# A change to a kernel

A Trainium2 kernel in raw Bass. Each change is traced through the code before it is run; then its result is given, and at the end why.

## The inputs

From the reference program:

~~~python
D_MODEL = 1024
BATCH = 1
SEQ = 1024
DEPTH = 2
DEC_BATCH = 8
DEC_SEQ = 8
PAST_LEN = 256
PAGE_SIZE = 128
N_A_LAYERS = DEPTH // 2
N_B_LAYERS = DEPTH - N_A_LAYERS
D_FF = 4 * D_MODEL
EPS = 1e-6
A_HEADS = 8
A_DK = D_MODEL // A_HEADS
A_DV = D_MODEL // A_HEADS
A_QK_W = A_HEADS * A_DK
A_V_W = A_HEADS * A_DV
A_CONV = 4
A_CHUNK = 64
A_CONV_W = 2 * A_QK_W + A_V_W
A_IN_W = A_CONV_W + A_V_W + 2 * A_HEADS
B_HEADS = 8
B_HD = D_MODEL // (2 * B_HEADS)
B_QK_W = B_HEADS * 2 * B_HD
B_V_W = B_HEADS * 2 * B_HD
ROPE_THETA = 500000.0
ROT_DIM = B_HD // 4
Q_BLOCK = 128
kernel_name = "yoco_gdn_diffattn_step"
~~~

The reference program's inputs, by name, type and shape:

~~~text
x_prompt: float32 [1, 1024, 1024]
x_sample: float32 [8, 8, 1024]
cache_k: float32 [20, 128, 8, 2, 64]
cache_v: float32 [20, 128, 8, 128]
page_table: int32 [8, 2]
state_delta: float32 [1, 8, 8, 128, 128]
state_conv: float32 [1, 8, 3, 3072]
ln_mix: float32 [2, 1024]
ln_mlp: float32 [2, 1024]
w_up: float32 [2, 1024, 4096]
w_down: float32 [2, 4096, 1024]
w_in_a: float32 [1, 1024, 4112]
conv_a: float32 [1, 4, 3072]
a_log: float32 [1, 8]
dt_bias: float32 [1, 8]
o_norm_a: float32 [1, 128]
w_out_a: float32 [1, 1024, 1024]
ln_kv: float32 [1024]
w_kv: float32 [1024, 2048]
k_norm: float32 [64]
w_q_b: float32 [1, 1024, 1024]
q_norm_b: float32 [1, 64]
lam_q1: float32 [1, 64]
lam_k1: float32 [1, 64]
lam_q2: float32 [1, 64]
lam_k2: float32 [1, 64]
subln_b: float32 [1, 128]
w_out_b: float32 [1, 1024, 1024]
~~~

## The kernel

This version passes the check below. Parts that the changes do not touch are left out, as marked.

~~~python
import math
import numpy as np
import concourse.bass as bass
from concourse import mybir
F32 = mybir.dt.float32
F32R = mybir.dt.float32r
BF16 = mybir.dt.bfloat16
I32 = mybir.dt.int32
ALU = mybir.AluOpType
ACT = mybir.ActivationFunctionType
AX = mybir.AxisListType
ds = bass.ds
P = 128
# ... lines 14 to 16 left out
NB, NQ = 8, 8
NS = NB * NQ
# ... lines 19 to 28 left out
U = SEQ // P + 1
UW = U * P
# ... lines 31 to 42 left out
def causal_mask():
    j, i = np.arange(P)[:, None], np.arange(P)[None, :]
    prompt = (i >= j).astype(np.float32)
    sample = ((i >= j) & (i // NQ == j // NQ)).astype(np.float32)
# ... lines 47 to 55 left out
def rope_tables():
    pos = np.concatenate([np.arange(SEQ), np.tile(PAST + np.arange(NQ), NB), np.zeros(TP - T)]).astype(np.float32)
# ... lines 58 to 67 left out
        self.sem, self.per = nc.alloc_semaphore(name), per
    def at(self, i, k=None):
# ... lines 70 to 80 left out
def program(nc, x_prompt, x_sample, cache_k, cache_v, page_table, state_delta, state_conv,
# ... lines 82 to 87 left out
    class Region:
        def __init__(self, at):
            self.at = at
        def tensor(self, name, shape, dt=F32):
            size = int(np.prod(shape[1:])) * (2 if dt == BF16 else 4)
            t = nc.alloc_sbuf_tensor_at(name, shape, dt, offset=base + self.at)
            self.at += (size + 31) // 32 * 32
            assert self.at <= top, (name, self.at, top)
            return t
    mem = Region(0)
# ... lines 98 to 115 left out
    PS = nc.alloc_psum_tensor("ps", [P, 8, 512], F32)
# ... lines 117 to 134 left out
    def hi_slab(act, s):
        act.wait_ge(w_scaled.sem, w_scaled.at(s.n))
        act.wait_ge(w_used.sem, w_used.at(s.n - 2))
        nc.scalar.activation(WH[s.slot][:, :, :], RAW[s.slot][:, :, :], ACT.Copy).then_inc(w_hi.sem, 1)
# ... lines 139 to 142 left out
    def slab_products(s, bank, xh, xl, ks, chunks, cols=None, first=True, last=True):
# ... lines 144 to 157 left out
    mem = Region(work_at)
# ... lines 159 to 168 left out
    keep = Region(top - 12288)
# ... lines 170 to 200 left out
    def start_sync(sp):
# ... lines 202 to 205 left out
        for t in range(U):
            if t == 4:
# ... lines 208 to 223 left out
                const(BM[:, :], np.repeat(np.eye(NB, dtype=np.float32), NQ, 0), "c_batch")
# ... lines 225 to 242 left out
                sum_bcast(pe, t - 1)
        sum_bcast(pe, U - 1)
        pe.wait_ge(r_in, 16 * N_ROWS)
        nc.tensor.transpose(PS[:, 3, 0:44], PROWS[:, :], IDENT[0:44, 0:44]).then_inc(s_tr.sem, 1)
        pe.wait_ge(s_cp.sem, s_cp.at(0))
        nc.tensor.transpose(PS[:, 3, 0:96], CROWS[:, :], IDENT[0:96, 0:96]).then_inc(s_tr.sem, 1)
        pe.wait_ge(l_dv.sem, l_dv.at(4))
        pe.wait_ge(s_cp.sem, s_cp.at(1))
        nc.tensor.matmul(PS[:, 3, 0:2], ONES[0:1, :], LSC[:, 4:6], start=True, stop=True).then_inc(l_pe.sem, 1)
        pe.wait_ge(t_lo.sem, t_lo.at(U - 1))
        for r in range(24):
            mm = nc.tensor.transpose(PS[:, 4 + r // 12, (r % 12) * 24:(r % 12) * 24 + 24],
                                     SROWS[:, r * P:(r + 1) * P], IDENT[0:24, 0:24])
        mm.then_inc(s_tr.sem, 1)
    def sum_bcast(pe, t):
        pe.wait_ge(t_dg.sem, t_dg.at(t))
        w = tile_width(t)
        nc.tensor.matmul(PS[:, t // 4, (t % 4) * P:(t % 4) * P + w], ONES[0:w, :], DIAG[t % 2][0:w, 0:w],
                         start=True, stop=True).then_inc(t_bc.sem, 1)
    def exp_ln_set():
        nc.scalar.preload_act_table_set("natural_log_exp_and_others")
    def start_scalar(act):
        exp_ln_set()
        for t in range(U):
            w = tile_width(t)
            act.wait_ge(x_in[t % 4], 16 * (t // 4 + 1))
            if t == 0:
                act.wait_ge(pads.sem, pads.at(0))
            act.wait_ge(t_ss.sem, t_ss.at(t - 1))
            nc.scalar.activation(SQ0[0:w, :], XIN[t % 4][0:w, :], ACT.Square,
                                 accum_out=SSC[0:w, t:t + 1]).then_inc(t_ss.sem, 1)
            act.wait_ge(t_tr.sem, t_tr.at(t))
            b = 4 + 2 * (t % 2)
            for half in range(2):
                ins = nc.scalar.activation(XH[:, 4 * half:4 * half + 4, t * P:t * P + w],
                                           PS[:, b + half, :].rearrange("p (k c) -> p k c", k=4)[:, :, 0:w], ACT.Copy)
            ins.then_inc(t_hi.sem, 1)
        act.wait_ge(s_tr.sem, s_tr.at(0))
        nc.scalar.activation(PAR[:, :], PS[:, 3, 0:44], ACT.Copy).then_inc(s_cp.sem, 1)
        act.wait_ge(s_tr.sem, s_tr.at(1))
        nc.scalar.activation(CW[:, :, :, :].rearrange("p a b c -> p (a b c)"), PS[:, 3, 0:96], ACT.Copy).then_inc(s_cp.sem, 1)
        act.wait_ge(l_dv.sem, l_dv.at(1))
        nc.scalar.activation(LSC[:, 2:4], LSC[:, 0:2], ACT.Exp).then_inc(l_ac.sem, 1)
        act.wait_ge(l_pe.sem, l_pe.at(0))
        nc.scalar.activation(LAM[:, :], PS[:, 3, 0:2], ACT.Copy).then_inc(s_cp.sem, 1)
        act.wait_ge(s_tr.sem, s_tr.at(2))
        nc.scalar.activation(SCT[:, :, :, :, :].rearrange("p s h b w -> p (s h b w)").rearrange("p (k c) -> p k c", k=2),
                             PS[:, 4:6, 0:288], ACT.Copy).then_inc(s_cp.sem, 1)
    def start_vector(dve):
        nc.vector.memset(XH[:, :, T:TP].bitcast(F32), 0.0)
        nc.vector.memset(XL[:, :, T:TP].bitcast(F32), 0.0)
        nc.vector.memset(MIX[:, :, T:TP], 0.0)
        nc.vector.memset(RSTD[:, T:TP], 0.0)
        nc.vector.memset(PS[:, 2:4, WIDTH[2]:GRP], 0.0)
        nc.vector.memset(SSC[:, :], 0.0).then_inc(pads.sem, 1)
        dve.wait_ge(c_in, 16 * N_CONST)
        for t in range(U):
            w = tile_width(t)
            dve.wait_ge(t_ss.sem, t_ss.at(t))
            dve.wait_ge(t_bc.sem, t_bc.at(t - 2))
            nc.vector.tensor_scalar(DIAG[t % 2][0:w, 0:w], IDENT[0:w, 0:w], SSC[0:w, t:t + 1], None,
                                    ALU.mult).then_inc(t_dg.sem, 1)
            dve.wait_ge(t_hi.sem, t_hi.at(t))
            b = 4 + 2 * (t % 2)
            for half in range(2):
                c = (slice(None), slice(4 * half, 4 * half + 4), slice(t * P, t * P + w))
                ins = nc.vector.tensor_tensor(XL[c], PS[:, b + half, :].rearrange("p (k c) -> p k c", k=4)[:, :, 0:w],
                                              XH[c].bitcast(F32), ALU.subtract)
            ins.then_inc(t_lo.sem, 1)
        dve.wait_ge(r_in, 16 * N_ROWS)
        nc.vector.tensor_tensor(LPROD[:, :, :], LROW[:, :, 0, :], LROW[:, :, 1, :], ALU.mult).then_inc(l_dv.sem, 1)
        dve.wait_ge(l_dv.sem, l_dv.at(0))
        nc.vector.tensor_reduce(LSC[:, 0:2], LPROD[:, :, :], AX.X, ALU.add).then_inc(l_dv.sem, 1)
        dve.wait_ge(l_ac.sem, l_ac.at(0))
        nc.vector.tensor_tensor(LSC[:, 6:7], LSC[:, 3:4], LSC[:, 2:3], ALU.subtract).then_inc(l_dv.sem, 1)
        dve.wait_ge(l_dv.sem, l_dv.at(2))
        for c, sign in ((4, 1.0), (5, -1.0)):
            nc.vector.tensor_scalar(LSC[:, c:c + 1], LSC[:, 6:7], -LAM_INIT, sign, ALU.add, ALU.mult).then_inc(l_dv.sem, 1)
    mem = Region(work_at)
    RP = [mem.tensor(f"conv_in_prompt{i}", [P, TAPS - 1 + SEQ]) for i in range(2)]
# ... lines 323 to 329 stand in the diff
    a_at = mem.at
    AT = mem.tensor("level_t", [P, 3, U, HB])
    a_t = mem.at
    TU = mem.tensor("inverse_pair", [P, 2, U, HB])
    a_u = mem.at
    UI = mem.tensor("inverse_t", [P, U, P])
    a_y = mem.at
    YY = mem.tensor("half_product", [P, U, HB])
    mem.at = a_y + UW * 4
    ATT = mem.tensor("attn_t", [P, U, P])
    a_k = mem.at
    KB = mem.tensor("k_scaled", [P, U, P])
    KD = mem.tensor("k_decayed", [P, U, P])
    VB = mem.tensor("v_scaled", [P, U, P])
    UU = [mem.tensor(f"u{i}", [P, P]) for i in range(2)]
    ST = [mem.tensor(f"state{i}", [P, P]) for i in range(2)]
    U8T = mem.tensor("u_sample_t", [P, P])
    OR = MIX[:, H - 1, :]
    U8 = mem.tensor("u_sample", [NS, P])
# ... lines 349 to 355 stand in the diff
    RN = Region(a_k).tensor("head_rstd", [P, TP])
    mem = Region(a_lt)
    WBR = mem.tensor("w_ba_raw", [P, KC, P])
    WBH = mem.tensor("w_ba_hi", [P, KC, P], F32R)
    WBL = mem.tensor("w_ba_lo", [P, KC, P], F32R)
    BAF = mem.tensor("ba_features", [P, TP])
    BA = mem.tensor("ba", [P, U, 16])
    GT = [mem.tensor(f"gate{i}", [P, H, U]) for i in range(4)]
    ADT = mem.tensor("a_log_dt", [P, 2, H])
    GZ = mem.tensor("g_by_batch", [P, H, NB])
    BO8 = mem.tensor("batch_ones", [P, P])
    BMF = mem.tensor("batch_mask_full", [P, NB])
    gp = nc.alloc_semaphore("gate_in")
    g_pool = Steps(nc, "gate_pool")
    g_pe = Steps(nc, "gate_pe")
    g_act = Steps(nc, "gate_scalar")
    g_dve = Steps(nc, "gate_vector")
    g_bf = Steps(nc, "gate_features")
    def gates_sync(sp):
        sp.wait_ge(t_dg.sem, t_dg.at(U - 1))
        sp.wait_ge(s_cp.sem, s_cp.at(3))
        end = 4 * D + 2 * H
        sp.dma_start(WBR[:, :, :], w_in_a[0, :, end - P:end].rearrange("(k p) c -> p k c", p=P)).then_inc(gp, 16)
        sp.dma_start(ADT[:, 0, :], a_log[0, :].partition_broadcast(P)).then_inc(gp, 16)
        sp.dma_start(ADT[:, 1, :], dt_bias[0, :].partition_broadcast(P)).then_inc(gp, 16)
        bo = np.kron(np.eye(P // NQ), np.ones((NQ, NQ))).astype(np.float32)
        sp.dma_start(BO8[:, :], nc.inline_tensor(bo, "c_batch_ones").ap()).then_inc(gp, 16)
        bm = np.zeros((P, NB), np.float32)
        bm[:NS] = np.repeat(np.eye(NB, dtype=np.float32), NQ, 0)
        sp.dma_start(BMF[:, :], nc.inline_tensor(bm, "c_batch_mask").ap()).then_inc(gp, 16)
    def gates_gpsimd(pool):
        pool.wait_ge(s_cp.sem, s_cp.at(0))
        pool.wait_ge(gp, 80)
        nc.gpsimd.tensor_tensor(WBR[:, :, :], WBR[:, :, :],
                                gain(G_MIX0).unsqueeze(2).to_broadcast([P, KC, P]), ALU.mult).then_inc(g_pool.sem, 1)
    def gates_tensor(pe):
        pe.wait_ge(g_dve.sem, g_dve.at(0))
        pe.wait_ge(t_lo.sem, t_lo.at(U - 1))
        pe.wait_ge(s_cp.sem, s_cp.at(3))
        for k in range(KC):
            for t, (w, x) in enumerate(((WBH, XH), (WBH, XL), (WBL, XH))):
                for g in range(3):
                    mm = nc.tensor.matmul(PS[:, 4 + g, 0:WIDTH[g]], w[:, k, :], x[:, k, g * GRP:g * GRP + WIDTH[g]],
                                          start=(k == 0 and t == 0), stop=(k == KC - 1 and t == 2))
        mm.then_inc(g_pe.sem, 1)
        pe.wait_ge(g_bf.sem, g_bf.at(0))
        pe.wait_ge(n_ln.sem, n_ln.at(1))
        for u in range(U):
            w = tile_width(u)
            mm = nc.tensor.transpose(PS[0:w, u // 3, (u % 3) * P:(u % 3 + 1) * P], BAF[:, u * P:u * P + w],
                                     IDENT[:, :])
        mm.then_inc(g_pe.sem, 1)
        pe.wait_ge(g_dve.sem, g_dve.at(10))
        for u in range(U):
            nc.tensor.matmul(PS[:, 5, u * H:(u + 1) * H], INC[:, 0 if u < U - 1 else 3, :], HSA[:, :, 0, u],
                             start=True, stop=True)
        for u in range(U):
            nc.tensor.matmul(PS[:, 6, u * H:(u + 1) * H], ONES[:, :] if u < U - 1 else BO8[:, :], HSA[:, :, 0, u],
                             start=True, stop=True)
        pe.wait_ge(g_dve.sem, g_dve.at(11))
        nc.tensor.matmul(PS[:, 7, 0:H * NB], ONES[:, :], GZ[:, :, :].rearrange("p h b -> p (h b)"),
                         start=True, stop=True).then_inc(g_pe.sem, 1)
    def gates_scalar(act):
        act.wait_ge(g_pool.sem, g_pool.at(0))
        nc.scalar.activation(WBH[:, :, :], WBR[:, :, :], ACT.Copy).then_inc(g_act.sem, 1)
        act.wait_ge(t_bc.sem, t_bc.at(U - 1))
        nc.scalar.activation(RSTD[:, 0:SEQ].rearrange("p (a c) -> p a c", a=2), PS[:, 0:2, :], ACT.Ln,
                             scale=1.0 / D, bias=EPS).then_inc(n_ln.sem, 1)
        nc.scalar.activation(RSTD[:, SEQ:T], PS[:, 2, 0:NS], ACT.Ln, scale=1.0 / D, bias=EPS).then_inc(n_ln.sem, 1)
        act.wait_ge(n_ln.sem, n_ln.at(1))
        nc.scalar.activation(RSTD[:, 0:T], RSTD[:, 0:T], ACT.Exp, scale=-0.5).then_inc(n_rs.sem, 1)
        act.wait_ge(g_dve.sem, g_dve.at(4))
        nc.scalar.activation(GT[0][:, :, :], GT[0][:, :, :], ACT.Exp, scale=-1.0).then_inc(g_act.sem, 1)
        nc.scalar.activation(GT[2][:, :, :], GT[1][:, :, :], ACT.Abs).then_inc(g_act.sem, 1)
        act.wait_ge(g_act.sem, g_act.at(2))
        nc.scalar.activation(GT[2][:, :, :], GT[2][:, :, :], ACT.Exp, scale=-1.0).then_inc(g_act.sem, 1)
        act.wait_ge(g_act.sem, g_act.at(3))
        nc.scalar.activation(GT[2][:, :, :], GT[2][:, :, :], ACT.Ln, bias=1.0).then_inc(g_act.sem, 1)
        nc.scalar.activation(ADT[:, 0, :], ADT[:, 0, :], ACT.Exp).then_inc(g_act.sem, 1)
        act.wait_ge(g_dve.sem, g_dve.at(13))
# ... lines 436 to 442 left out
    def gates_vector(dve):
# ... lines 444 to 485 left out
        for i in range(3):
            nc.vector.memset(QKV[i][:, T:UW], 0.0)
        step(nc.vector.memset(QD[:, T:UW], 0.0))
# ... lines 489 to 529 left out
    d_uc = Steps(nc, "u_copied", U + 1)
# ... lines 531 to 557 left out
    def delta_sync(sp, h, g):
# ... lines 559 to 561 left out
        if h is not None:
            sp.wait_ge(d_at.sem, d_at.at(h))
            sp.wait_ge(d_py.sem, d_py.at(h))
            sp.dma_start(SB8[:, :, :], state_delta[0, :, ds(h, 1), :, :].rearrange("b a k v -> k (a b) v")
# ... lines 566 to 568 left out
        if h is not None:
# ... lines 570 to 572 left out
            sp.dma_start(delta_sample[0, :, ds(h, 1), :, :].rearrange("b a k v -> k (a b) v"), SB8[:, :, :]).then_inc(d_so, 16)
# ... lines 574 to 630 left out
    def delta_levels_tensor(pe, h):
        def half(r):
            L, G = r // 3 + 1, r % 3
            if L < LV - 1:
                pe.wait_ge(d_at.sem, d_at.at(h, 3 * L + G + 1))
            if L == 1:
                pe.wait_ge(d_t0.sem, d_t0.at(h, G + 1))
                pe.wait_ge(d_sc.sem, d_sc.at(h, G + 1))
                pe.wait_ge(d_vk.sem, d_vk.at(h, G + 1))
            else:
                pe.wait_ge(d_tu.sem, d_tu.at(h, r - 2))
                pe.wait_ge(d_yc.sem, d_yc.at(h, r - 2))
            pe.sem_inc(d_go, 1)
            for x in range(level_units(L, G)):
                u = 3 * G + x
                if L == LV - 1:
                    mm = nc.tensor.matmul(PS[HB:P, G, hcols(x)], LX[:, u, :], TI[0:HB, u, :], start=True, stop=True)
                    continue
                for v in range(2):
                    q = half_rows(v)
                    mm = nc.tensor.matmul(PS[q, G, hcols(x)], AT[q, L % 3, u, :], TI[q, u, :], start=True, stop=True)
            mm.then_inc(d_py.sem, 1)
        def join(r):
            L, G = r // 3 + 1, r % 3
            pe.wait_ge(d_yc.sem, d_yc.at(h, r + 1))
            if r >= 2:
                pe.wait_ge(d_tu.sem, d_tu.at(h, r - 1))
            else:
                pe.wait_ge(d_sc.sem, d_sc.at(h))
            if L == 1:
                pe.wait_ge(d_u0.sem, d_u0.at(h, G + 1))
            pe.sem_inc(d_go, 1)
            for x in range(level_units(L, G)):
                u = 3 * G + x
                if L == LV - 1:
                    mm = nc.tensor.matmul(PS[0:HB, 3 + r % 2, hcols(x)], YY[HB:P, u, :], UC[HB:P, u, :],
                                          start=True, stop=True)
                    continue
                for v in range(2):
                    q = half_rows(v)
                    nc.tensor.matmul(PS[q, 3 + r % 2, hcols(x)], UC[q, u, :], YY[q, u, :], start=True, stop=True)
                for v in range(2):
                    q = half_rows(v)
                    mm = nc.tensor.matmul(PS[q, 3 + r % 2, hcols(3 + x)], YY[q, u, :], UC[q, u, :], start=True, stop=True)
            mm.then_inc(d_pz.sem, 1)
        for r in range(NR):
            half(r)
            if r >= 1:
                join(r - 1)
        join(NR - 1)
        for G in range(NG):
            pe.wait_ge(d_yc.sem, d_yc.at(h))
            pe.wait_ge(d_tu.sem, d_tu.at(h, NR - 2 + G))
            pe.wait_ge(d_dc.sem, d_dc.at(h, G + 1))
            for x in range(3):
                u = 3 * G + x
                mm = nc.tensor.matmul(PS[:, G, cols(x)], KB[:, u, :], UI[:, u, :], start=True, stop=True)
            mm.then_inc(d_pw.sem, 1)
    def scan_u(pe, h, t):
        if t == 0:
            pe.wait_ge(d_tu.sem, d_tu.at(h))
            pe.wait_ge(d_wc.sem, d_wc.at(h))
        else:
            pe.wait_ge(d_uc.sem, d_uc.at(h, t))
            pe.wait_ge(d_st.sem, d_st.at(h, t))
        nc_last = nc.tensor.matmul(PS[:, 3, 0:P], UI[:, t, :], VB[:, t, :], start=True, stop=(t == 0))
        if t > 0:
            nc_last = nc.tensor.matmul(PS[:, 3, 0:P], WT[:, t, :], ST[t % 2][:, :], start=False, stop=True)
        nc_last.then_inc(d_pu.sem, 1)
    def scan_o(pe, h, t):
        if t == 0:
            pe.wait_ge(d_am.sem, d_am.at(h))
        pe.wait_ge(d_uc.sem, d_uc.at(h, t + 1))
        if t > 0:
            pe.wait_ge(d_oc.sem, d_oc.at(h, t))
        if t > 0:
            nc.tensor.matmul(PS[:, 4, 0:P], ST[t % 2][:, :], QD[:, cols(t)], start=True, stop=False)
        nc.tensor.matmul(PS[:, 4, 0:P], UU[t % 2][:, :], ATT[:, t, :], start=(t == 0), stop=True).then_inc(d_po.sem, 1)
        nc.tensor.matmul(PS[:, 5, 0:P], KD[:, t, :], UU[t % 2][:, :], start=True, stop=True).then_inc(d_ps.sem, 1)
    def scan_sample_u(pe, h):
# ... lines 711 to 721 stand in the diff
        last = U - 1
# ... lines 723 to 732 stand in the diff
        mm.then_inc(d_po.sem, 1)
    def scan_sample_state(pe, h):
        last = U - 1
        pe.wait_ge(d_uz.sem, d_uz.at(h))
        pe.wait_ge(d_st.sem, d_st.at(h, U - 1))
        for half in range(2):
            mm = nc.tensor.matmul(PS[:, 5 - half, :], KD[0:NS, last, :], UZ[:, 4 * half:4 * half + 4, :],
                                  start=True, stop=True)
        mm.then_inc(d_ps.sem, 1)
    def first_products(pe, n):
        for b in range(3):
            pe.wait_ge(a_ev.sem, a_ev.at(n.n, b + 1) - 4)
            for t, (w, x) in enumerate(((WH, XH), (WH, XL), (WL, XH))):
                nc.tensor.matmul(PS[:, b, 0:GRP], w[n.slot][:, 0, :], x[:, 0, b * GRP:(b + 1) * GRP],
                                 start=t == 0, stop=False)
    def delta_window_tensor(pe, h, g):
        for s in range(4):
            if g is not None:
                n = in_slab(g, s)
                pe.wait_ge(w_lo.sem, w_lo.at(n.n))
                if s == 0:
                    pe.wait_ge(n_ln.sem, n_ln.at(1))
                    if h is not None:
                        pe.wait_ge(d_wc.sem, d_wc.at(h))
                        pe.wait_ge(a_ev.sem, a_ev.at(n.n - 1))
            for k in range(KC):
                if h is not None and s < 2:
                    if k % 2 == 0:
                        scan_u(pe, h, 4 * s + k // 2)
                    else:
                        scan_o(pe, h, 4 * s + k // 2)
                if h is not None and s == 2:
                    if k == 0:
                        scan_sample_u(pe, h)
                    elif k == 1:
                        scan_sample_o(pe, h)
                    elif k == 5:
                        scan_sample_state(pe, h)
                if g is not None and s == 2 and 2 <= k < 5:
                    pe_norm(pe, q_pe, q_sq, q_ln, 2 * g, k - 2)
                if h is not None and s == 3 and 1 <= k < 4:
                    pe_norm(pe, o_pe, o_sq, o_ln, h, k - 1)
                if g is not None and s == 3 and k == 4:
                    tail_tensor(pe, h, g)
                if g is not None and s == 3 and k >= 5:
                    if k == 6:
                        pe.wait_ge(a_tc.sem, a_tc.at(g))
                    pe_norm(pe, q_pe, q_sq, q_ln, 2 * g + 1, k - 5)
                if g is not None and s > 0 and k == 0:
                    first_products(pe, n)
                elif g is not None:
                    mm = slab_products(n, 0, XH, XL, [k], KC)
            if g is not None:
                mm.then_inc(w_used.sem, 1)
    def tail_tensor(pe, h, g):
        pe.wait_ge(a_ev.sem, a_ev.at(4 * g + 2))
        if h is None:
            pe.wait_ge(q_ln.sem, q_ln.at(2 * g, 3))
        else:
            pe.wait_ge(o_ln.sem, o_ln.at(h, 3))
        for s in range(3):
            mm = nc.tensor.transpose(PS[0:27, 7, cols(s)], TAIL[:, s, :], IDENT[:, :])
        mm.then_inc(a_tp.sem, 1)
    def act_norm(act, sq, pe_s, ln, i, src, scale):
        nc.scalar.activation(SQ[:, :], src, ACT.Square).then_inc(sq.sem, 1)
        for c in range(3):
            act.wait_ge(pe_s.sem, pe_s.at(i, c + 1))
            nc.scalar.activation(RN[:, c * GRP:(c + 1) * GRP], PS[:, 6 + c % 2, 0:GRP], ACT.Ln,
                                 scale=scale, bias=EPS).then_inc(ln.sem, 1)
        act.wait_ge(ln.sem, ln.at(i, 3))
        nc.scalar.activation(RN[:, :], RN[:, :], ACT.Exp, scale=-0.5).then_inc(ln.sem, 1)
    def silu(act, g, s, more=False):
        if s < 3:
            act.wait_ge(a_cv.sem, a_cv.at(3 * g + s))
            nc.scalar.activation(QKV[s][:, 0:T], QKV[s][:, 0:T], ACT.Silu).then_inc(a_si.sem, 1)
        else:
            act.wait_ge(a_ev.sem, a_ev.at(4 * g + 3))
            nc.scalar.activation(ZS[:, :], ZS[:, :], ACT.Silu).then_inc(a_si.sem, 1)
        if not more:
            exp_ln_set()
    def delta_main_scalar(act, h, slab):
        act.wait_ge(d_pu.sem, d_pu.at(h, 0))
        for G in range(NG):
            act.wait_ge(d_df.sem, d_df.at(h, G + 1))
            for x in range(3):
                u = 3 * G + x
                ins = nc.scalar.activation(DB[:, cols(u)], DT[:, cols(u)], ACT.Exp, bias=HS[:, 0, u:u + 1])
            ins.then_inc(d_ex.sem, 1)
            c = slice(G * GW, (G + 1) * GW)
            act.wait_ge(d_ex.sem, d_ex.at(h, 2 * G + 1))
            nc.scalar.activation(DT[:, c], DT[:, c], ACT.Exp).then_inc(d_ex.sem, 1)
        for G in range(NG):
            act.wait_ge(d_pg.sem, d_pg.at(h, G + 1))
            nc.scalar.activation(QD[:, G * GW:(G + 1) * GW], PS[:, G, 0:GW], ACT.Exp).then_inc(d_ec.sem, 1)
        for G in range(NG):
            act.wait_ge(d_tk.sem, d_tk.at(h, G + 1))
            if G == 0:
                act.wait_ge(o_mu.sem, o_mu.at(h, 0))
            nc.scalar.activation(g3(VB, G), b3(VT_BANK[G]), ACT.Copy)
            act.wait_ge(d_sc.sem, d_sc.at(h, G + 1))
            for x in range(3):
                u = 3 * G + x
                ins = nc.scalar.activation(KD[:, u, :], PS[:, G, cols(x)], ACT.Copy, scale=HS[:, 4, u:u + 1])
            ins.then_inc(d_vk.sem, 1)
        for r in range(NR):
            L, G = r // 3 + 1, r % 3
            n = level_units(L, G)
            if r == 10:
                hi_slab(act, slab)
            act.wait_ge(d_py.sem, d_py.at(h, r + 1))
            if L == 1:
                act.wait_ge(d_kk.sem, d_kk.at(h))
            else:
                act.wait_ge(d_pz.sem, d_pz.at(h, r - 2))
            rows = slice(0, P) if L < LV - 1 else half_rows(1)
            nc.scalar.activation(gc(YY, G, n)[rows], PS[rows, G, 0:n * HB], ACT.Copy).then_inc(d_yc.sem, 1)
            if L == LV - 1:
                for v in range(2):
                    q = half_rows(v)
                    ins = nc.scalar.activation(g3(UI, G)[q, :, hcols(v)], UC[q, 3 * G:3 * G + 3, :], ACT.Copy)
                ins.then_inc(d_dc.sem, 1)
        for G in range(NG):
            act.wait_ge(d_pw.sem, d_pw.at(h, G + 1))
            act.wait_ge(d_py.sem, d_py.at(h))
            nc.scalar.activation(g3(WT, G), b3(G), ACT.Copy, scale=-1.0).then_inc(d_wc.sem, 1)
    def u_scalar(act, h, t):
        act.wait_ge(d_pu.sem, d_pu.at(h, t + 1))
        if t < U - 1:
            if t >= 2:
                act.wait_ge(d_ps.sem, d_ps.at(h, t - 1))
            else:
# ... lines 864 to 870 stand in the diff
        act.wait_ge(d_po.sem, d_po.at(h, t + 1))
        if t == 0:
            act.wait_ge(o_mu.sem, o_mu.at(h, 0))
        w = tile_width(t)
        nc.scalar.activation(OR[:, t * P:t * P + w],
                             PS[:, 4 if t < U - 1 else 3, 0:w], ACT.Copy).then_inc(d_oc.sem, 1)
    def delta_window_scalar(act, h, g):
        for s in range(4):
            for x in range(4):
                if x == 1 and g is not None and s < 3:
                    hi_slab(act, in_slab(g, s + 1))
                if h is not None and (s < 2 or (s == 2 and x == 0)):
                    u_scalar(act, h, 4 * s + x)
                    o_scalar(act, h, 4 * s + x)
                if x == 2 and g is not None and s == 1:
                    silu(act, g, 0)
            if g is not None and s == 2:
                act.wait_ge(a_si.sem, a_si.at(4 * g + 0))
                if h is not None:
                    act.wait_ge(d_at.sem, d_at.at(h))
                    act.wait_ge(d_py.sem, d_py.at(h))
                    act.wait_ge(q_mu.sem, q_mu.at(2 * h + 1))
                    act.wait_ge(d_pw.sem, d_pw.at(h))
                act_norm(act, q_sq, q_pe, q_ln, 2 * g, QKV[0][:, 0:TP], 1.0)
                silu(act, g, 1)
            if s == 3:
                if h is not None:
                    act.wait_ge(d_oc.sem, d_oc.at(h))
                    if g is not None:
                        act.wait_ge(q_mu.sem, q_mu.at(2 * g))
                    else:
                        act.wait_ge(d_py.sem, d_py.at(h))
                        act.wait_ge(d_pw.sem, d_pw.at(h))
                    act_norm(act, o_sq, o_pe, o_ln, h, OR[:, :], 1.0 / DH)
                if g is not None:
                    act.wait_ge(a_tp.sem, a_tp.at(g))
                    act.wait_ge(a_to, 32 * g)
                    nc.scalar.activation(TAILT[:, :, :].rearrange("p s c -> p (s c)"), PS[0:27, 7, 0:GW],
                                         ACT.Copy).then_inc(a_tc.sem, 1)
                    act.wait_ge(a_si.sem, a_si.at(4 * g + 1))
                    if h is not None:
                        act.wait_ge(o_mu.sem, o_mu.at(h, 1))
                    else:
                        act.wait_ge(q_mu.sem, q_mu.at(2 * g))
                    act_norm(act, q_sq, q_pe, q_ln, 2 * g + 1, QKV[1][:, 0:TP], 1.0)
                    silu(act, g, 2, more=True)
                    silu(act, g, 3)
    def bc(col, n=P):
        return col.unsqueeze(2).to_broadcast([P, col.shape[1], n])
    def delta_main_vector(dve, h, slab):
        dve.wait_ge(d_pu.sem, d_pu.at(h, 0))
        def differences(G):
            dve.wait_ge(d_pg.sem, d_pg.at(h, G + 1))
            for x in range(3):
                u = 3 * G + x
                ins = nc.vector.tensor_scalar(DT[:, cols(u)], PS[:, G, cols(x)], HS[:, 2, u:u + 1], 0.0,
                                              ALU.subtract, ALU.min)
            ins.then_inc(d_df.sem, 1)
        differences(0)
        differences(1)
        dve.wait_ge(d_so, 32 * h)
        for G in range(NG):
            dve.wait_ge(d_kk.sem, d_kk.at(h, G + 1))
            dve.wait_ge(d_ex.sem, d_ex.at(h, 2 * G + 2))
            kk = b3(KK_BANK[G])
            for v in range(2):
                q = half_rows(v)
                nc.vector.tensor_tensor(g3(LT, G)[q], kk[q, :, hcols(v)], w3(DB, G)[q, :, hcols(v)], ALU.mult)
            q = half_rows(0)
            nc.vector.scalar_tensor_tensor(g3(LX, G), kk[q, :, hcols(1)], -1.0, w3(DB, G)[q, :, hcols(1)], ALU.mult,
                                           ALU.mult).then_inc(d_lt.sem, 1)
            nc.vector.tensor_tensor(g3(ATT, G), b3(QK_BANK[G]), w3(DT, G), ALU.mult).then_inc(d_lt.sem, 1)
            if G == 0:
                differences(2)
        for G in range(NG):
            dve.wait_ge(d_tk.sem, d_tk.at(h, G + 1))
            if G == 0:
                dve.wait_ge(o_mu.sem, o_mu.at(h, 0))
            nc.vector.tensor_tensor(g3(KB, G), b3(G), bc(HS[:, 3, 3 * G:3 * G + 3]), ALU.mult).then_inc(d_sc.sem, 1)
        for G in range(NG):
# ... lines 951 to 954 left out
        for r in range(NR):
            L, G = r // 3 + 1, r % 3
            n = level_units(L, G)
            if r == 1:
                dve.wait_ge(d_lt.sem, d_lt.at(h))
                nc.vector.memset(UI[HB:P, :, 0:HB], 0.0)
                nc.vector.memset(UI[0:HB, U - 1, HB:P], 0.0)
            elif 4 <= r < 7:
                c = slice((r - 4) * GW, (r - 3) * GW)
                dve.wait_ge(d_ec.sem, d_ec.at(h, r - 3))
                nc.vector.tensor_tensor(QD[:, c], QD[:, c], QKV[0][:, c], ALU.mult)
# ... lines 966 to 977 left out
            else:
                q = half_rows(0)
                nc.vector.tensor_copy(g3(UI, G, n)[q, :, hcols(1)],
                                      PS[q, 3 + r % 2, 0:n * HB].rearrange("p (u c) -> p u c", u=n)).then_inc(d_tu.sem, 1)
    def state_vector(dve, h, t):
# ... lines 983 to 993 left out
        for half in range(2):
            b = slice(4 * half, 4 * half + 4)
            nc.vector.tensor_tensor(SB8[:, b, :], SB8[:, b, :], PS[:, 5 - half, :].rearrange("p (b c) -> p b c", b=4),
                                    ALU.add).then_inc(d_st.sem, 1)
    def conv_tap(dve, h, g, s, w):
# ... lines 999 to 1006 left out
        for out, src in ((QKV[s][:, 0:SEQ], RP[s % 2][:, w:w + SEQ]),
                         (QKV[s][:, SEQ:T].rearrange("p (b q) -> p b q", b=NB), RS[s % 2][:, :, w:w + NQ])):
# ... lines 1009 to 1013 left out
    def evacuate(dve, g, s):
# ... lines 1015 to 1035 left out
        nc.vector.tensor_tensor(q[:, :, o:o + NQ], PS[:, 2, r:r + NS].rearrange("p (b q) -> p b q", b=NB),
# ... lines 1037 to 1041 left out
        nc.vector.tensor_copy(TAIL[:, s, o:o + NB * o].rearrange("p (b w) -> p b w", b=NB),
                              q[:, :, NQ:NQ + o]).then_inc(a_ev.sem, 1)
# ... lines 1044 to 1109 left out
    def delta_window_gpsimd(pool, h, g):
        for s in range(4):
            if g is not None and s < 3:
                scale_slab(pool, in_slab(g, s + 1), G_MIX0)
            if s == 2 and h is not None:
                pool.wait_ge(d_po.sem, d_po.at(h))
                pool.wait_ge(d_si, 16 * h + 16)
                nc.gpsimd.tensor_tensor(SB8[:, :, :], SB8[:, :, :], bc(E8[:, :]), ALU.mult).then_inc(d_uz.sem, 1)
                pool.wait_ge(d_uc.sem, d_uc.at(h))
# ... lines 1119 to 1178 left out
    mem = Region(mix_at)
    OL = mem.tensor("mix_lo", [P, H, TP], F32R)
    mem = Region(mix_at)
    HID0 = [mem.tensor(f"hidden0_{n}", [P, 4, TP], F32R) for n in ("hi", "lo")]
    mem = Region(work_at)
# ... lines 1184 to 1188 left out
    YT = Region(work_at).tensor("y_rows", [P, 2, D])
    mem = Region(work_at)
# ... lines 1191 to 1196 left out
    class Proj:
# ... lines 1198 to 1220 left out
        def tensor(self, pe):
            def body(j):
                for s in range(2):
                    n = self.slab(j, s)
                    pe.wait_ge(w_lo.sem, w_lo.at(n.n))
                    pe.wait_ge(self.free.sem, self.free.at(2 * j + s - 2))
                    for k in range(KC):
                        if isinstance(j, int) and s == 0:
                            pe.wait_ge(self.lo.sem, self.lo.at(k))
                        mm = slab_products(n, 3 * s, OH, OL, [k], KC)
                    mm.then_inc(w_used.sem, 1)
            body(0)
            with pe.Fori(1, KC // 2) as j:
                body(j)
        def scalar(self, act):
            self.mix_ready(act)
            for k in range(KC):
                nc.scalar.activation(OH[:, k, :], MIX[:, k, :], ACT.Copy).then_inc(self.hi.sem, 1)
# ... lines 1239 to 1286 left out
    class Mlp:
        def __init__(self, name, nb, layer, gain_col, before, next_gain, last):
            self.nb, self.layer, self.gain, self.next_gain, self.last = nb, layer, gain_col, next_gain, last
# ... lines 1290 to 1344 left out
        def tensor(self, pe):
            def body(part, kind, g, par, s, n, o, op, u, up, d, after):
                first = part == "head" and s == 0
                pe.wait_ge(w_lo.sem, w_lo.at(n.n))
                if kind == "up":
                    pe.wait_ge(self.free.sem, self.free.at(o - 2))
                    for k in range(KC):
                        if first:
                            self.before.x_ready(pe, k)
                        mm = slab_products(n, 3 * op, XH, XL, [k], KC)
                    mm.then_inc(w_used.sem, 1)
                    if first:
                        pe.wait_ge(self.before.sums.sem, self.before.sums.at(KC - 1))
                        for c in range(3):
                            if c == 2:
                                pe.wait_ge(self.rs.sem, self.rs.at(0, 1))
                            nc.tensor.matmul(PS[:, 6 + c % 2, 0:WIDTH[c]], ONES[:, :], SQA[:, c * GRP:c * GRP + WIDTH[c]],
                                             start=True, stop=True).then_inc(self.ss.sem, 1)
                    return
                if s == 0:
                    pe.wait_ge(self.lo.sem, self.lo.at(4 * g + 3))
                for a in range(2):
                    pe.wait_ge(self.free.sem, self.free.at(o + a - 2))
                    mm = slab_products(n, 3 * ((op + a) % 2), HID[par][0], HID[par][1], range(4), 4,
                                       cols=slice(a * P, (a + 1) * P))
                    mm.then_inc(self.half.sem if a == 0 else w_used.sem, 1)
            self.run(pe, body)
        def scalar(self, act):
            def body(part, kind, g, par, s, n, o, op, u, up, d, after):
                if after != "next" or not self.last:
# ... lines 1375 to 1383 left out
                if kind == "up":
# ... lines 1385 to 1388 left out
                    nc.scalar.activation(HID[par][0][:, s, :], t, ACT.Copy).then_inc(self.hid.sem, 1)
                elif part == "tail" and g == 7 and not self.last:
                    for a in range(2):
                        m = 2 * s + a
                        act.wait_ge(self.free.sem, self.free.at(o + a))
                        nc.scalar.activation(XH[:, m, :], ACC[:, m, :], ACT.Copy).then_inc(self.xh.sem, 1)
# ... lines 1395 to 1397 left out
        def vector(self, dve):
            def body(part, kind, g, par, s, n, o, op, u, up, d, after):
                if after != "next" or not self.last:
# ... lines 1401 to 1409 left out
                for a in range(2):
# ... lines 1411 to 1419 left out
                    if part == "tail" and g == 7 and not self.last:
# ... lines 1421 to 1427 left out
        def gpsimd(self, pool):
            def body(part, kind, g, par, s, n, o, op, u, up, d, after):
                if after != "next":
                    scale_slab(pool, Next(n), self.gain if after == "up" else None)
                elif not self.last:
# ... lines 1433 to 1437 left out
                elif part == "tail" and g == 7 and not self.last:
# ... lines 1439 to 1458 left out
    mem = Region(work_at)
# ... lines 1460 to 1475 left out
    QZ = mem.tensor("q_by_batch", [P, NB * (P + NQ)])
# ... lines 1477 to 1491 left out
    PGT = Region(cw_at).tensor("page_numbers", [1, NB * NPG], I32)
    MASKF = Region(ks1_at).tensor("masks_f32", [P, 4 * P + NS])
    KCT = Region(probs1_at).tensor("cache_keys_t", [P, NB * NPG, P])
# ... lines 1495 to 1561 left out
    def att_sync(sp):
# ... lines 1563 to 1572 left out
        mask[:, 4 * P:] = np.where((q // NQ == k // NQ) & (k % NQ <= q % NQ), 0.0, NEG)
# ... lines 1574 to 1582 left out
        def key_pages(h, before=None):
# ... lines 1584 to 1603 left out
        def body(j, a):
            h = 2 * j + a
            last = is_head(j, a, H - 1)
            if not last:
# ... lines 1608 to 1623 left out
            if last:
# ... lines 1625 to 1690 left out
    def values(pe, h, p):
# ... lines 1692 to 1701 left out
        else:
            pe.wait_ge(b_vin, 16 * NB * NPG * (h + 1))
            for n in range(NB * NPG):
                b = n // NPG
                nc.tensor.matmul(PS[:, 6, b * NQ:(b + 1) * NQ], CP[:, n, :], PTS[:, n % NPG, b * NQ:(b + 1) * NQ],
                                 start=(n == 0), stop=False, skip_group_check=True)
            mm = nc.tensor.matmul(PS[:, 6, 0:NS], VT[0:NS, NT, :], PTS[0:NS, 2, :], start=False, stop=True,
                                  skip_group_check=True)
# ... lines 1710 to 1714 left out
        mm = nc.tensor.matmul(PS[:, 6, SUMS:SUMS + w], ONES[:, :], SQO[p % 2][:, 0:w], start=True, stop=i == NT)
# ... lines 1716 to 1746 left out
    def att_tensor(pe):
        pe.wait_ge(mlp0.free.sem, mlp0.free.at(95))
        att_first_head_tensor(pe)
        def body(j, a):
            h = 2 * j + a
            first, last = is_head(j, a, 0), is_head(j, a, H - 1)
# ... lines 1753 to 1809 left out
            if last:
# ... lines 1811 to 1913 left out
    def att_out(act, h, p):
# ... lines 1915 to 1918 left out
        nc.scalar.activation(OTB[p % 2][:, 0:w], PS[:, 6, 0:w], ACT.Copy).then_inc(b_oc.sem, 1)
# ... lines 1920 to 1928 left out
    def att_scalar(act):
# ... lines 1930 to 1947 left out
        def body(j, a):
            h = 2 * j + a
            first, last = is_head(j, a, 0), is_head(j, a, H - 1)
            def cache_keys(r):
# ... lines 1952 to 1954 left out
                nc.scalar.activation(KCT[:, 4 * r:4 * r + 4, :].rearrange("p n c -> p (n c)"), PS[:, 4 + r % 2, :],
                                     ACT.Copy).then_inc(b_pc.sem, 1)
            def to_token(dst, banks_of, ready, done, out_sem):
# ... lines 1958 to 1960 left out
                for g in range(3):
                    act.wait_ge(ready.sem, ready.at(h, g + 1))
                    b = banks_of[g]
                    if g < 2:
                        nc.scalar.activation(dst[:, 3 * g:3 * g + 3, :], b3(b), ACT.Copy).then_inc(done.sem, 1)
                    else:
                        nc.scalar.activation(dst[:, 6:8, :], b3(b, 2), ACT.Copy)
                        nc.scalar.activation(dst[0:NS, 8, :], PS[0:NS, b, 2 * P:3 * P], ACT.Copy).then_inc(done.sem, 1)
# ... lines 1969 to 1996 left out
            def probs_t(i):
# ... lines 1998 to 2004 left out
                nc.scalar.activation(dst, src, ACT.Copy).then_inc(b_tc.sem, 1)
# ... lines 2006 to 2008 left out
            nc.scalar.activation(PTS[:, 0:2, :].rearrange("p n c -> p (n c)"), PS[:, 5, 0:2 * NS], ACT.Copy)
            nc.scalar.activation(PTS[0:NS, 2, :], PS[0:NS, 5, 2 * NS:3 * NS], ACT.Copy).then_inc(b_sc.sem, 1)
            if last:
# ... lines 2012 to 2076 left out
    def att_vector(dve):
# ... lines 2078 to 2135 left out
        def body(j, a):
            h = 2 * j + a
            first, last = is_head(j, a, 0), is_head(j, a, H - 1)
# ... lines 2139 to 2141 left out
            for m in range(2):
# ... lines 2143 to 2145 left out
                ins = nc.vector.tensor_copy(
                    QZ[r, :].rearrange("p (b c) -> p b c", b=NB)[:, :, m * NS:m * NS + NQ],
# ... lines 2148 to 2191 left out
            for i in range(NT):
                if i == 6 and not last:
# ... lines 2194 to 2196 left out
                if not last:
# ... lines 2198 to 2209 left out
                if not last:
# ... lines 2211 to 2311 left out
    def _(act):
# ... lines 2313 to 2319 left out
        result_copy(act, lambda dst, src: nc.scalar.activation(dst, src, ACT.Copy), 0)
# ... lines 2321 to 2342 left out
_OUTS = [(1, SEQ, D), (NB, NQ, D), (1, SEQ, H, 2, B_HD), (1, SEQ, H, 2 * B_HD), (NB, NQ, H, 2, B_HD),
         (NB, NQ, H, 2 * B_HD), (1, 1, H, DH, DH), (1, NB, H, DH, DH), (1, 1, TAPS - 1, CONVW),
# ... lines 2345 to 2359 left out
~~~

## The check

Each version is built for the chip and then run in the instruction-level simulator with its race detector on. The run must end, and the outputs must be finite and agree with the reference within bounds. A version can fail by a data race, a semaphore race, a deadlock, NaN or inf, wrong values, a read of memory that it has not written, or a refusal by the build. The simulator fills memory that was never written with NaN and refuses most reads of bytes that still belong to an earlier tile. The race detector takes semaphore waits and drains, with what follows from them, as order. Queue order serves between TensorE's matmuls and transposes, except in the row-tile case below; on another engine it does not order a compute instruction's write after an earlier compute instruction's read, whatever the distance. It also counts as data races, when nothing orders them, two engines on one PSUM bank and 32-partition quadrant, reads included; two matmuls from different row tiles of one tiling mode into one bank and quadrant; and two Pool instructions in which different Q7 cores both read or both write the same 16 partitions, the cores being counted from each operand's start partition. A wait on an engine's compute instruction covers its earlier compute instructions. Most reads of SBUF or PSUM bytes last written under another tensor's name are refused, padding included.

## Change 1, to the kernel above

~~~diff
--- before.py
+++ after.py
@@ -323,7 +323,8 @@
     RS = [mem.tensor(f"conv_in_sample{i}", [P, NB, TAPS - 1 + NQ]) for i in range(2)]
     QKV = [mem.tensor(f"{n}_t", [P, UW]) for n in "qkv"]
     ZS = mem.tensor("z_silu", [P, TP])
-    QD = mem.tensor("q_decayed", [P, UW])
+    a_q = mem.at
+    mem.at += UW * 4
     a_lt = mem.at
     LT = mem.tensor("lower_t", [P, U, HB])
     LX = mem.tensor("lower_cross_t", [HB, U, HB])
@@ -349,7 +350,9 @@
     assert mem.at <= top - 12288, (mem.at, top - 12288)
     SB8 = Region(a_lt).tensor("state_sample", [P, NB, P])
     SQ = Region(a_at).tensor("squares", [P, TP])
-    WT = Region(a_t).tensor("w_t", [P, U, P])
+    QW = Region(a_q).tensor("q_decayed_and_w_t", [P, 2, (a_t - a_q) // 4])
+    QD = QW[:, 0, 0:UW]
+    WT = QW[:, 1, 0:UW].rearrange("p (u c) -> p u c", u=U)
     DT = Region(a_u).tensor("decay_t", [P, UW])
     DB = Region(a_y).tensor("decay_beta_t", [P, UW])
     UZ = Region(a_y).tensor("u_by_batch", [NS, NB, P])
@@ -711,11 +714,12 @@
         pe.wait_ge(d_uc.sem, d_uc.at(h, U - 1))
         pe.wait_ge(d_si, 16 * h + 16)
         last = U - 1
-        nc.tensor.matmul(PS[:, 3, NS:P], VB[:, last, :], UI[:, last, NS:P], start=True, stop=True)
+        nc.tensor.matmul(PS[:, 3, P + NS:2 * P], VB[:, last, :], UI[:, last, NS:P], start=True, stop=True)
         for b in range(NB):
-            nc.tensor.matmul(PS[:, 3, b * NQ:(b + 1) * NQ], SB8[:, b, :], WT[:, last, b * NQ:(b + 1) * NQ],
+            nc.tensor.matmul(PS[:, 3, 0:2 * P].rearrange("p (a c) -> p a c", a=2)[:, :, b * NQ:(b + 1) * NQ],
+                             SB8[:, b, :], QW[:, :, last * P + b * NQ:last * P + (b + 1) * NQ],
                              start=(b == 0), stop=False, skip_group_check=True)
-        mm = nc.tensor.matmul(PS[:, 3, 0:NS], VB[:, last, :], UI[:, last, 0:NS], start=False, stop=True,
+        mm = nc.tensor.matmul(PS[:, 3, P:P + NS], VB[:, last, :], UI[:, last, 0:NS], start=False, stop=True,
                               skip_group_check=True)
         mm.then_inc(d_pu.sem, 1)
     def scan_sample_o(pe, h):
@@ -723,10 +727,6 @@
         pe.wait_ge(d_uc.sem, d_uc.at(h, U))
         pe.wait_ge(d_oc.sem, d_oc.at(h, U - 1))
         nc.tensor.transpose(PS[:, 4, 0:P], U8T[:, :], IDENT[:, :]).then_inc(d_pu.sem, 1)
-        for b in range(NB):
-            nc.tensor.matmul(PS[:, 3, b * NQ:(b + 1) * NQ], SB8[:, b, :],
-                             QD[:, last * P + b * NQ:last * P + (b + 1) * NQ],
-                             start=(b == 0), stop=False, skip_group_check=True)
         pe.wait_ge(d_uc.sem, d_uc.at(h))
         mm = nc.tensor.matmul(PS[:, 3, 0:NS], U8[:, :], ATT[0:NS, last, 0:NS], start=False, stop=True,
                               skip_group_check=True)
@@ -864,7 +864,7 @@
                 act.wait_ge(d_ps.sem, d_ps.at(h, 0))
             nc.scalar.activation(UU[t % 2][:, :], PS[:, 3, 0:P], ACT.Copy, scale=HS[:, 1, t:t + 1]).then_inc(d_uc.sem, 1)
         else:
-            nc.scalar.activation(U8T[:, :], PS[:, 3, 0:P], ACT.Copy).then_inc(d_uc.sem, 1)
+            nc.scalar.activation(U8T[:, :], PS[:, 3, P:2 * P], ACT.Copy).then_inc(d_uc.sem, 1)
             act.wait_ge(d_pu.sem, d_pu.at(h))
             nc.scalar.activation(U8[:, :], PS[0:NS, 4, 0:P], ACT.Copy, scale=HS[0:NS, 1, t:t + 1]).then_inc(d_uc.sem, 1)
     def o_scalar(act, h, t):
~~~

### Trace

1. Hunks in order.
 (a) `QD` loses its own tensor; `a_q` records the offset and `mem.at += UW * 4` skips the same space.
 (b) `WT` at `a_t` loses its own tensor. `QW = Region(a_q).tensor("q_decayed_and_w_t", [P, 2, (a_t - a_q) // 4])` appears, with `QD` and `WT` as views.
 (c) `scan_sample_u`: the tail product moves to bank 3, columns 192:256. The eight batch matmuls take a two-part moving operand and write two 8-column runs each; the closing product moves to 128:192.
 (d) `scan_sample_o`: its eight batch matmuls with `QD` go.
 (e) `u_scalar`: the last tile reads bank 3, columns 128:256.
 No semaphore increment or wait changes.

2. Addresses. UW = 9·128 = 1152, so the skip is 4608 bytes, a multiple of 32, and `a_lt` stays. `HB` is defined in an omitted line; the two halves `hcols(0)` and `hcols(1)` of 128 columns give 64. `LT` takes 9·64·4 = 2304 bytes, `LX` 2304, `AT` 6912. Thus a_t − a_q = 4608 + 4608 + 6912 = 16128 and each part has 4032 columns. Part 0 starts at `a_q`, part 1 at a_q + 16128 = `a_t`. Both views lie where the old tensors lay.

3. Does the enlarged tensor pass the end of its region? It ends at a_t + 16128. From `a_t`, `TU` and `UI` take 4608 each, `a_y` is a_t + 9216, `ATT` begins at a_t + 13824 and ends at a_t + 18432. The whole layout, which continues far beyond, is already held by `assert mem.at <= top - 12288`. `QW` ends inside `ATT`, so its own assertion holds. Overlapping fixed allocations are already in use here, as with `SB8` over `LT`.

4. Who owns the bytes by name? Part 0, columns 0:1152, is written by `memset(QD[:, T:UW])` and, for each head, by the Exp from `PS[:, G, 0:GW]` and the multiply in passes r = 4, 5, 6. Those three groups of 384 columns fill 1152. Part 1 is written by `activation(g3(WT, G), b3(G), ACT.Copy, scale=-1.0)` for G = 0, 1, 2, again 1152 columns. Both go through `QW`, also at the padding columns. Reads `QD[:, cols(t)]` and `WT[:, t, :]` use the same name. Between the two parts lie `LT`, `SB8` and `AT`, but no operand names those bytes.

5. Could a strided read of `QW` count as covering the gap, and so clash with `SB8`? The new operand has two runs of 8 columns with a step of 4032. In `start_scalar`, ACT may write `XH` for tile t+1, in strided runs, while DVE reads `XH` for tile t, with no wait from ACT on `t_lo` in that loop. Bounding ranges there would interleave and count as a race in the passing kernel; accesses must be judged by their exact runs. The gap is harmless.

6. Is the operand legal? For b = 0 the columns are 1024:1032 and for b = 7 1080:1088, all below 1152. The moving shape is [128, 2, 8], the stationary operand `SB8[:, b, :]` is [128, 128], both F32 in SBUF. The output `PS[:, 3, 0:2 * P].rearrange(...)` is [128, 2, 8] with a step of 128 columns inside one 2 KiB bank. The partition comes from dim 0 only, and a step of 4032 elements fits the 16-bit field that the Trainium skill's SBUF page names. Sixteen output columns are within 512. For an F32 matmul output such as this one, the skill's PSUM page puts only a speed price on non-contiguous patterns.

7. Accumulation bits in bank 3, by hand. The tail matmul, start=True, writes 192:256. Batch b = 0, start=True, clears the bank's bits, leaves the tail's data, and writes 0:8 and 128:136. Batch 1, start=False, finds clear bits at 8:16 and 136:144 and overwrites. Batch 7 writes 56:64 and 184:192. The product `VB` by `UI`, start=False, then adds onto 128:192, where every bit is set. Columns 0:64 keep the QD part with bits set. The rule is the PSUM page's: clearing affects bits over the bank, not data.

8. Do the bits and data of 0:64 survive until `scan_sample_o`? Between k = 0 and k = 1 of s = 2 the PE runs `first_products` on banks 0 to 2, then the transpose into bank 4. `slab_products(n, 0, ...)` is given base bank 0 with three column groups. Its body is omitted, but `a_ev` evacuation reads `PS[:, 2, ...]`, and the scan in bank 3 already alternates with it. `pe_norm` begins at k = 2 and its reader uses banks 6 and 7. Nothing printed starts a group in bank 3. `ATT`, start=False, then adds onto 0:64: state times q plus the u term, as before.

9. Was the QD part computed from the same values? The eight matmuls now run earlier. `SB8` is loaded under `pe.wait_ge(d_si, 16 * h + 16)`, which precedes them. The pool scales it only after `pool.wait_ge(d_po.sem, d_po.at(h))`, and `d_po` is raised last by `scan_sample_o`. Both old and new places see the unscaled state.

10. Is QD ready so early? The multiply on DVE carries no increment, but DVE's later `d_tu` increments cover it, and `scan_u` at t = 0 waits `d_tu.at(h)`. `WT` is covered by `d_wc.at(h)` in the same place. Both waits are on the PE queue before s = 2. `scan_o` already reads `QD` for tile 1 in s = 0.

11. Bank sharing. ACT's last use of bank 3 before the sample is the copy of u for tile 7; `pe.wait_ge(d_uc.sem, d_uc.at(h, U - 1))` covers it. ACT then copies 128:256 to `U8T` after `d_pu` from the closing u product. The PE meanwhile goes past `d_uc.at(h, U)`, transposes into bank 4, and touches bank 3 again only after `d_uc.at(h)`, which comes after both ACT copies. The removed loop was itself after `d_uc.at(h, U)`; its removal takes no wait with it. The sample output is read from `PS[:, 3, 0:64]` after `d_po.at(h, 9)`.

12. Columns 64:128 of bank 3 are no longer written by the sample and no longer read: ACT reads 128:256 for u (64 batch columns, 64 tail columns, all written) and 0:64 for o. `U8T` keeps its [P, P] shape, so the transpose gets complete data.

13. Does the open group at 0:64 upset the builder or simulator while ACT reads 128:256? The batch matmuls and the closing product have `skip_group_check=True`, as has the `ATT` product with stop=True. Columns 128:192 end with stop=True, 192:256 are their own closed group. No column of the open part is read. On hardware, the Trainium skill also allows a synchronised read in mid group.

14. Row tiles: the `ATT` product uses 64 rows, the sample's earlier ones in bank 3 use 128. ACT's copies, waited for through `d_uc.at(h)`, stand between them, so they cannot overlap.

15. The views: `QD` and `WT` are now access patterns, and results such as `g3(UI, G)[q, :, hcols(v)]` already slice patterns again. The `(u c)` split is over a contiguous 1152-column run. The body of `g3` is omitted; nothing printed needs a handle.

16. Weighing. No fault was found. The riskiest access is the two-part matmul whose columns 0:64 stay half finished through ACT's read. It is closed by the single start at b = 0 and by `pe.wait_ge(d_uc.sem, d_uc.at(h))` before the `ATT` product. The forecast is a pass, with small doubt left for omitted helpers.

Verdict before the run: it passes the check (chance of passing: 88 in 100).

### Result

The version passed the check. It also gave the right result on a Trainium2 chip.

## Why change 1 passed

A near version read memory that it had not written, or went out of bounds:

~~~text
RuntimeError: Attempt to read data for sbuf tensor q_decayed_and_w_t_118 (id: 74) accessed memory that's potentially conflicting with
  - q_decayed_98 (line 93, 
~~~

From that version to this one:

~~~diff
--- before.py
+++ after.py
@@ -325,5 +325,5 @@
     ZS = mem.tensor("z_silu", [P, TP])
     a_q = mem.at
-    QD = mem.tensor("q_decayed", [P, UW])
+    mem.at += UW * 4
     a_lt = mem.at
     LT = mem.tensor("lower_t", [P, U, HB])
@@ -351,6 +351,7 @@
     SB8 = Region(a_lt).tensor("state_sample", [P, NB, P])
     SQ = Region(a_at).tensor("squares", [P, TP])
-    WT = Region(a_t).tensor("w_t", [P, U, P])
     QW = Region(a_q).tensor("q_decayed_and_w_t", [P, 2, (a_t - a_q) // 4])
+    QD = QW[:, 0, 0:UW]
+    WT = QW[:, 1, 0:UW].rearrange("p (u c) -> p u c", u=U)
     DT = Region(a_u).tensor("decay_t", [P, UW])
     DB = Region(a_y).tensor("decay_beta_t", [P, UW])
~~~

The widened operand could most easily have broken on who owns its bytes. `QW[:, :, last * P + b * NQ:last * P + (b + 1) * NQ]` reads two runs of 8 columns, 4032 columns apart. The check says that most reads of bytes last written under another tensor's name are refused.

The near version kept `QD = mem.tensor("q_decayed", [P, UW])` and a separate `w_t`, and laid `QW` over them. Its message reports a read of `q_decayed_and_w_t_118` conflicting with `q_decayed_98`. The printed part breaks off there; `w_t` was likely a conflict too. The reading instruction is likely the new batch matmul, the only printed operand that names `QW` directly.

Here `QD = QW[:, 0, 0:UW]` and `WT = QW[:, 1, 0:UW].rearrange(...)` make the Exp, the multiply, the memset and the `WT` copies write under the name that the matmul reads. `mem.at += UW * 4` keeps the addresses. `TU` shares bytes with part 1, but the `WT` copies rewrite all 1152 columns before the read.

The second risk is the sum left open in bank 3, columns 0:64. The PSUM page's rule decides it: one start at `b == 0` clears bits, not data, and every later product there has `start=False`. `pe.wait_ge(d_uc.sem, d_uc.at(h))` keeps the `ATT` product behind ACT's copies.

The trace in hindsight. The forecast was right. Step 4 decided it: it asks which name writes each run, the very point on which the near version failed. Steps 7 and 8 close the accumulation risk, and steps 9 and 10 the earlier reads of `SB8` and `QD`. Recounted: 2304 + 2304 + 6912 + 4608 = 16128 bytes, 4032 columns; `QW` ends at a_t + 16128, inside `ATT`, which ends at a_t + 18432.

Step 5 rests on a guess: whether the `XH` accesses really overlap depends on the left-out PE waits before `t_tr`. Steps 8 and 15 lean on the left-out bodies of `slab_products` and `g3`. The pass settles that `g3` accepts the `WT` view and that the gap raises no fault; it does not show how the detector treats gaps.

To carry over. When one strided operand is made to span two buffers through a new tensor laid over them, check that the last write before the read, to each byte it reads, goes through that tensor's name, as views, and not through the old tensors at the same addresses.
